# A change to a kernel

A Trainium2 kernel in raw Bass. Each change is traced through the code before it is run; then its result is given, and at the end why.

## The inputs

From the reference program:

~~~python
D_MODEL = 1024
BATCH = 1
SEQ = 512
DEPTH = 1
MIX_W = 1024
CONV_K = 3
CONV_GROUPS = 8
N_HEADS = 16
HEAD_DIM = 64
N_KV = 4
HPG = N_HEADS // N_KV
KV_W = N_KV * HEAD_DIM
L_CMP = 32
STRIDE_CMP = 16
CMP_HIDDEN = 128
L_SEL = 64
N_SEL_BLOCKS = 16
WINDOW = 512
Q_BLOCK = 16
CHUNK = 128
GM_GROUPS = 8
GM_GW = MIX_W // GM_GROUPS
N_BRANCH = 3
EPS = 1e-6
NEG = -1e30
A_OFF = 0
A_COLS = 4 * MIX_W
B_OFF = A_OFF + A_COLS
B_COLS = 2 * MIX_W + 6 * KV_W + 3 * N_HEADS
C_OFF = B_OFF + B_COLS
C_COLS = 3 * MIX_W
G_OFF = C_OFF + C_COLS
G_COLS = N_BRANCH * D_MODEL
IN_COLS = G_OFF + G_COLS
_first_inputs = first_inputs
_narrow_inputs = first_inputs
N_META = 16
BLOCK_Q = 128
SB_HEADS = 4
SP_HEADS = 4
IDX_HEADS = 8
IDX_DIM = 32
TOPK_MAX = 256
DF_HEADS = 4
N_BUCKETS = 32
MAX_DISTANCE = 128
N_BIAS_HEADS = SP_HEADS + DF_HEADS
D_FF = 2816
CONV_WIDTH = 3
NEG_INF = -1e30
SB_W = SB_HEADS * HEAD_DIM
SP_W = SP_HEADS * HEAD_DIM
DF_W = DF_HEADS * 2 * HEAD_DIM
D_IN = sum(SPLITS)
def setup_inputs(seed=0):
    out = dict(first_inputs(seed))
    for name, value in second_inputs(seed + 1).items():
        if name != "x":
            out[name + "_2"] = value
    for name, value in third_inputs(seed + 2).items():
        if name != "x":
            out[name + "_3"] = value
    return out
def setup_inputs(seed=0):
    import zlib
    import numpy as np
    out = dict(_drawn_inputs(seed))
    spreads = {}
    factors = {'lam_k1_2': 4.607,
     'norm_mix_g_3': 2.684,
     'fox_q_norm_g_3': 2.842,
     'fox_k_norm_g_3': 10.315,
     'conv_norm_g_3': 4.849,
     'conv_norm_b_3': 12.338,
     'norm_ffn_g_3': 3.605,
     'ffn_dw_b_3': 2.993}
    for name, (base, spread) in spreads.items():
        noise = np.random.default_rng([zlib.crc32(name.encode()), seed]).standard_normal(out[name].shape)
        drawn = base * np.exp(spread * noise) if base else spread * noise
        out[name] = __import__('jax').numpy.asarray(drawn.astype(out[name].dtype))
    for name, factor in factors.items():
        out[name] = (out[name] * factor).astype(out[name].dtype)
    return out
~~~

## The kernel

This version passes the check below. Parts that the changes do not touch are left out, as marked.

~~~python
import math
from contextlib import ExitStack, contextmanager
import numpy as np
import concourse.bass as bass
from concourse import mybir
F32 = mybir.dt.float32
F32R = mybir.dt.float32r
ALU = mybir.AluOpType
ACT = mybir.ActivationFunctionType
AX_X = mybir.AxisListType.X
P = 128
D = 1024
KT = D // P
S = 512
# ... lines 15 to 68 left out
    def tile(self, t, T, rows=P):
        return self.hi[0:rows, t, 0:T], self.lo[0:rows, t, 0:T]
class WeightStream:
# ... lines 72 to 85 left out
        at = first + c
# ... lines 87 to 92 left out
    def round(self, act, first, c, r=0, per=0):
        at = first + c
# ... lines 95 to 99 left out
        act.activation(self.hi[:, at % CUT, :], self.raw[:, at % RAW, :], ACT.Copy).then_inc(self.hi_done, 1)
    def rest(self, pool, first, c, r=0, per=0):
        at = first + c
# ... lines 103 to 129 left out
        cols = slice(half * w, (half + 1) * w)
# ... lines 131 to 135 left out
class Phase:
    def __init__(self, steps, tiles, act_step=None, dve_step=None, act_links=0, dve_links=0, parts=None):
        self.steps, self.tiles, self.act_step, self.dve_step, self.parts = steps, tiles, act_step, dve_step, parts
        self.act_links, self.dve_links, self.cuts = act_links, dve_links, 0 if parts is None else 1
        self.per_step = sum((ks + KT - 1) // KT for _, ks, _ in tiles)
# ... lines 141 to 143 left out
def project_phases(nc, ws, phases, n, w, unroll, scratch=()):
    for number, ph in enumerate(phases):
        ph.first = ws.take(ph.per_step * ph.steps)
        ph.per = ph.per_step * unroll
        ph.base = sum(e.steps for e in phases[:number])
        ph.act_base = sum(e.steps * e.act_links for e in phases[:number])
        ph.dve_base = sum(e.steps * (e.dve_links + e.cuts) for e in phases[:number])
        assert ph.per % CUT == 0 or ph.steps <= 2 * unroll
        assert number == 0 or phases[number - 1].steps % unroll == 0
        assert ph.parts is None or number == len(phases) - 1
    with stage(nc, "act_done", "step_done", "act_link", "dve_link", "rest_done") as (sems, sbuf, psum, begin):
# ... lines 155 to 169 left out
        def _(pool):
            for ph in phases:
                def ahead(r, count, _):
                    at = Round(ph.first, r, ph.per)
                    for u in range(count):
                        for c in range(u * ph.per_step, (u + 1) * ph.per_step):
                            ws.rest(pool, *at.args(c + AHEAD))
                        if ph.parts is not None:
# ... lines 178 to 183 left out
        def _(pe):
            for ph in phases:
                def multiply(r, count, start):
                    at = Round(ph.first, r, ph.per)
                    for u in range(count):
# ... lines 189 to 191 left out
                        for j, (source, ks, rows) in enumerate(ph.tiles):
# ... lines 193 to 203 left out
        def _(act):
            for ph in phases:
                def finish(r, count, start):
                    at = Round(ph.first, r, ph.per)
                    for u in range(count):
# ... lines 209 to 211 left out
                        if ph.act_step is not None:
                            act.wait_ge(ws.used, ph.first + (i + 1) * ph.per_step)
                            chain = Chain(act, act_link, ph.act_base + i * ph.act_links)
                            last = ph.act_step(act, chain, i, lambda j: out_of(u, j), {k: v[:, u] for k, v in tmp.items()})
                            last.then_inc(step_done if ph.dve_step is None else act_done, 1)
                            assert chain.n == ph.act_links
                rounds(act, ph.steps, unroll, finish)
        if any(ph.dve_step is not None for ph in phases):
            @block.vector
            def _(dve):
                for ph in phases:
                    def finish(r, count, start):
                        for u in range(count):
                            i = r * unroll + u
                            if ph.act_step is not None:
# ... lines 227 to 229 left out
                            if ph.parts is not None and not start:
                                dve.wait_ge(rest_done, (r - 1) * unroll + u + 1)
                            chain = Chain(dve, dve_link, ph.dve_base + i * (ph.dve_links + ph.cuts))
                            last = ph.dve_step(dve, chain, i, lambda j: out_of(u, j), {k: v[:, u] for k, v in tmp.items()})
                            if ph.parts is not None:
# ... lines 235 to 288 left out
def rms_norm(nc, k, A, source, T, n, w, gain, shift=None, halves=None, dest=None):
    with stage(nc, "squared", "summed", "mean_done", "root_done", "scale_done", "spread", "loaded", "scaled", "full_done", "hi_done", "lo_done", "added") as (sems, sbuf, psum, begin):
# ... lines 291 to 305 left out
        def _(act):
# ... lines 307 to 312 left out
            if halves is not None:
                for t in range(KT):
                    act.wait_ge(scaled, t + 1)
                    if shift is not None:
                        act.activation(full[:, t % 4, :], full[:, t % 4, :], ACT.Identity, bias=shift(t)).then_inc(full_done, 1)
                        act.wait_ge(full_done, t + 1)
                    act.activation(halves.hi[:, t, 0:T], full[:, t % 4, :], ACT.Copy).then_inc(hi_done, 1)
        @block.gpsimd
        def _(pool):
            if halves is not None:
# ... lines 323 to 345 left out
        def _(dve):
# ... lines 347 to 353 left out
            dve.reciprocal(scale[:, 0], scale[:, 1]).then_inc(scale_done, 1)
# ... lines 355 to 358 left out
            for t in range(KT):
                if halves is not None and t >= 4:
# ... lines 361 to 366 left out
                if dest is not None:
# ... lines 368 to 373 left out
            if dest is None:
# ... lines 375 to 401 left out
def paced(*spans):
    marks = []
    for lane, (weights, begin, end) in enumerate(spans):
        at, total = 0.0, sum(weights)
# ... lines 406 to 413 left out
        for _ in program:
# ... lines 415 to 433 left out
    def __init__(self, at, opens, closes, ks, products, act=None, dve=None, store=None, act_after=0, dve_after=0):
        self.at, self.opens, self.closes, self.ks, self.products = at, opens, closes, ks, products
        self.act, self.dve, self.store, self.act_after, self.dve_after = act, dve, store, act_after, dve_after
class Dense(Lane):
    def __init__(self, sem, psum, ws, units, chunks):
# ... lines 439 to 443 left out
        self.slots = sum(unit.ks for unit in units) + 1
        self.weights = [1] * self.slots
        assert sum(len(unit.opens) for unit in units) == chunks == sum(unit.closes for unit in units)
# ... lines 447 to 452 left out
        for u, unit in enumerate(units):
            before = self.takes[u - 2] if u >= 2 else 0
            self.takes.append(before + (unit.act is not None) + (unit.dve is not None))
# ... lines 456 to 459 left out
    def turn(self, k, unit):
# ... lines 461 to 472 left out
    def sp(self, sp):
        def finish(u):
            if self.units[u].store is not None:
# ... lines 476 to 478 left out
        for u, unit in enumerate(self.units):
            for k in range(unit.ks):
                if self.turn(k, unit):
# ... lines 482 to 490 left out
    def pool(self, pool):
        for u, unit in enumerate(self.units):
            for k in range(unit.ks):
                if self.turn(k, unit):
# ... lines 495 to 500 left out
    def pe(self, pe):
        for u, unit in enumerate(self.units):
# ... lines 503 to 516 left out
    def act(self, act):
        def finish(u):
            if self.units[u].act is not None:
# ... lines 520 to 522 left out
        for u, unit in enumerate(self.units):
            for k in range(unit.ks):
                if self.turn(k, unit):
# ... lines 526 to 534 left out
    def dve(self, dve):
        def finish(u):
            if self.units[u].dve is not None:
# ... lines 538 to 540 left out
        for u, unit in enumerate(self.units):
# ... lines 542 to 551 left out
def feature_units(ws, at, source, n, w, act=None, dve=None, store=None, ready=None, act_after=0, dve_after=0):
    def unit(half):
        cols = slice(half * w, (half + 1) * w)
        def products(pe, slot, k, acc):
            block = slice(k * P, (k + 1) * P)
            x_hi, x_lo = source(k)
            if ready is not None and half == 0:
# ... lines 559 to 561 left out
        def taker(take):
            return None if take is None else lambda eng, acc: take(eng, half, acc[:, 0:w])
# ... lines 564 to 569 left out
        rows = min(P, tok - t * P)
        cols = slice(t * P, t * P + rows)
# ... lines 572 to 582 left out
class HeadNorm(Lane):
    def __init__(self, sem, sbuf, psum, k, A, heads, dim, n, w, rows=P, gains=None):
        self.k, self.A, self.heads, self.dim, self.n, self.w, self.rows, self.gains = k, A, heads, dim, n, w, rows, gains
# ... lines 586 to 596 left out
        self.weights = [1] * self.slots
# ... lines 598 to 600 left out
        rows = self.A["rows_of_halves" if self.per == 2 else "rows_of_tiles"]
        sp.dma_start(self.to_rows[:, :], rows[0:self.groups, 0:len(self.heads) * P]).then_inc(self.loaded, 16)
        yield
    def act(self, act):
        for i, (tile, _) in enumerate(self.heads):
# ... lines 606 to 635 left out
    def dve(self, dve):
        for _ in self.heads:
# ... lines 638 to 643 left out
        dve.reciprocal(self.scale[:, 0], self.scale[:, 1]).then_inc(self.inverted, 1)
        yield
        if self.gains is not None:
            dve.wait_ge(*self.gains)
        yield
        for i, (tile, gain) in enumerate(self.heads):
            dve.wait_ge(self.spread, i + 1)
            dve.scalar_tensor_tensor(self.flat(tile), self.flat(tile), gain, self.wide[0:self.rows, :, 0:self.w], ALU.mult, ALU.mult
                                     ).then_inc(self.done, 1)
            yield
class Part:
    def __init__(self, q, keys, table, values, gate=None, extra=None, penalty=None):
        self.q, self.keys, self.table, self.values = q, keys, table, values
        self.gate, self.extra, self.penalty = gate, extra, penalty
        self.nq, self.nk = q.shape[1], keys.shape[1]
        self.blocks = [(c, min(P, self.nk - c)) for c in range(0, self.nk, P)]
class PairAttend(Lane):
    ITEMS, TURN, WEIGH = 4, 3, 4
    def __init__(self, sem, sbuf, psum, k, groups, wide, longest, tables=None, score_sets=1):
        self.k, self.groups, self.tables, self.sets, self.longest = k, groups, tables, score_sets, longest
        self.items, self.of = [], []
        for g, (members, out) in enumerate(groups):
            for m, item in enumerate(members):
                self.items.append(item)
# ... lines 668 to 674 stand in the diff
        self.scores_ready, self.max_ready, self.exp_done = sem("scores_ready"), sem("max_ready"), sem("exp_done")
        self.row_inverted, self.weights_ready, self.turned = sem("row_inverted"), sem("weights_ready"), sem("turned")
        self.turned_read, self.weighted, self.out_read = sem("turned_read"), sem("weighted"), sem("out_read")
        self.biased, self.first_weighed, self.built = sem("biased"), sem("first_weighed"), sem("built")
        self.probs = sbuf("probs", [P, 2 * self.ITEMS, longest])
        self.bias_sum = sbuf("bias_sum", [P, longest]) if self.penalties_to[N] else None
        self.probs_t = sbuf("probs_t", [P, 4, 512])
        self.low = sbuf("low", [P, 2 * self.ITEMS, 1])
        self.row_sum = sbuf("row_sum", [P, 2 * self.ITEMS, 1])
        self.row_inv = sbuf("row_inv", [P, 2 * self.ITEMS, 1])
        self.scores = psum("scores", [P, 2 * score_sets, 1024 if wide else 512])
        self.turn = psum("turn", [P, 512])
# ... lines 687 to 692 stand in the diff
        return self.scores[0:self.items[i][m].nq, 2 * (i % self.sets) + m, c:e]
    def pool(self, pool):
        if self.tables is not None:
            build, firsts = self.tables
            for s in range(self.slots):
                if s == 0:
                    build(pool, 0).then_inc(self.built, 1)
                if s >= 1 and s - 1 in firsts and firsts.index(s - 1) + 1 < len(firsts):
                    n = firsts.index(s - 1) + 1
                    if n >= 2:
                        pool.wait_ge(self.max_ready, 2 * firsts[n - 1])
                    build(pool, n).then_inc(self.built, 1)
                yield
    def pe(self, pe):
        N = len(self.items)
        def scores(i):
            a, b, _ = self.items[i]
            if i >= self.sets:
                pe.wait_ge(self.max_ready, 2 * (i - self.sets + 1))
            pieces = [(c, min(a.nk, c + 512)) for c in range(0, a.nk, 512)]
            for c, e in pieces:
                for m, part in ((0, a), (1, b)):
                    last = pe.matmul(self.score_at(i, m, c, e), part.q, part.keys[:, c:e], start=True, stop=part.extra is None)
                    if e == a.nk and part.extra is None:
                        last.then_inc(self.scores_ready, 1)
            if a.extra is not None:
                for c, e in pieces:
                    for m, part in ((0, a), (1, b)):
                        last = pe.matmul(self.score_at(i, m, c, e), part.extra[0][:, 0:part.nq], part.extra[1][:, c:e], start=False, stop=True)
                        if e == a.nk:
# ... lines 723 to 734 stand in the diff
            g, opens, closes = self.of[i]
            pe.wait_ge(self.turned_read, self.turns_to[i + 1])
            if opens and g >= 1:
                pe.wait_ge(self.out_read, g)
            for n, (c, kb) in enumerate(a.blocks):
                for m, part in ((0, a), (1, b))[:1 if joined else 2]:
                    rows = slice(0, P) if joined else slice(m * HD, (m + 1) * HD)
                    last = pe.matmul(self.out_acc[rows, 0:part.nq], part.values[n], self.probs_t[0:kb, 2 * (i % 2) + m, n * part.nq:(n + 1) * part.nq],
                                     start=opens and n == 0, stop=closes and n == len(a.blocks) - 1)
            last.then_inc(self.weighted, 1)
        for s in range(self.slots):
            turns = s - self.TURN if 0 <= s - self.TURN < N else None
            if s < N:
                scores(s)
            if turns is not None:
# ... lines 750 to 765 stand in the diff
                at, table = self.place(i, m), part.table
                if part.penalty is not None:
                    if n_biased >= 1:
                        dve.wait_ge(self.max_ready, 2 * i + m)
                    n_biased += 1
                    dve.tensor_tensor(self.bias_sum[0:part.nq, 0:part.nk], part.table, part.penalty, ALU.add).then_inc(self.biased, 1)
                    dve.wait_ge(self.biased, n_biased)
                    table = self.bias_sum[0:part.nq, 0:part.nk]
                if self.tables is not None and m == 0 and i in self.tables[1]:
                    dve.wait_ge(self.built, self.tables[1].index(i) + 1)
                dve.wait_ge(self.scores_ready, 2 * i + m + 1)
                if m == 0 and i >= self.ITEMS:
                    dve.wait_ge(self.turned, self.turns_to[i - self.ITEMS + 1])
                dve.tensor_tensor_reduce(self.probs[0:part.nq, at, 0:part.nk], self.score_at(i, m, 0, part.nk), table,
                                         1.0, 3e38, ALU.add, ALU.min, self.low[0:part.nq, at, :]).then_inc(self.max_ready, 1)
        def share(i):
# ... lines 782 to 788 stand in the diff
                dve.wait_ge(self.first_weighed, done // 2 + 1)
                dve.scalar_tensor_tensor(rows[0], rows[0], inv[0], rows[1], ALU.mult, ALU.add).then_inc(self.weights_ready, 1)
            else:
                for m, part in ((0, a), (1, b)):
                    gated = () if part.gate is None else (ALU.mult,)
                    dve.tensor_scalar(rows[m], rows[m], inv[m], part.gate, ALU.mult, *gated).then_inc(self.weights_ready, 1)
        for s in range(self.slots):
            if s < N:
                lowest(s)
            if 1 <= s < N + 1:
                invert(s - 1)
                share(s - 1)
            yield
    def act(self, act):
        N = len(self.items)
        def exponential(i, m):
            part, at = self.items[i][m], self.place(i, m)
            rows = self.probs[0:part.nq, at, 0:part.nk]
            act.wait_ge(self.max_ready, 2 * i + m + 1)
            act.activation(rows, rows, ACT.Exp, bias=self.low[0:part.nq, at, :], scale=-1.0,
                           accum_out=self.row_sum[0:part.nq, at, :]).then_inc(self.exp_done, 1)
        def read_turned(i, m):
            part, n = self.items[i][m], self.turns_to[i] + m
            act.wait_ge(self.turned, n + 1)
# ... lines 813 to 818 stand in the diff
            last = act.activation(to[0:rows, 0:len(full) * part.nq], self.turn[0:rows, 0:len(full) * part.nq], ACT.Copy)
            for b, (c, kb) in enumerate(rest, len(full)):
                cols = slice(b * part.nq, (b + 1) * part.nq)
                last = act.activation(to[0:kb, cols], self.turn[0:kb, cols], ACT.Copy)
            last.then_inc(self.turned_read, 1)
        for s in range(self.slots):
            turns = s - self.TURN if 0 <= s - self.TURN < N else None
            done = s - self.WEIGH - 1
            if done >= 0 and self.of[done][2]:
                g = self.of[done][0]
                out = self.groups[g][1]
                act.wait_ge(self.weighted, done + 1)
                act.activation(out, self.out_acc[:, 0:out.shape[1]], ACT.Copy).then_inc(self.out_read, 1)
            if turns is not None:
# ... lines 833 to 839 stand in the diff
            yield
def tiles_of(buffer, n, w, offset=0):
    return lambda t: buffer[:, t, offset:offset + n * w]
def tile_at(buffer, i, n, w, offset=0):
    return buffer[:, bass.ds(i, 1), offset:offset + n * w].rearrange("p a (n w) -> p (a n) w", n=n)
def merge(nc, k, ws, h, branches, merged, n, w, opens=True, out=None):
    def phase(number, y, ks, rows, bias_at):
        first, last = opens and number == 0, number == len(branches) - 1
        def gate(act, chain, i, acc, tmp):
            bias = 0.0 if bias_at is None else k.vec[:, bass.ds(bias_at + i, 1)]
            return act.activation(tmp["gate"], acc(0), ACT.Sigmoid, bias=bias)
        def combine(dve, chain, i, acc, tmp):
            if first:
                return dve.tensor_tensor(tile_at(merged, i, n, w), tmp["gate"], acc(1), ALU.mult)
            chain.link(dve.tensor_tensor(tmp["gate"], tmp["gate"], acc(1), ALU.mult))
            return dve.tensor_tensor(tile_at(merged, i, n, w), tile_at(merged, i, n, w), tmp["gate"], ALU.add)
        parts = None
        if out is not None and last:
            parts = (lambda i, tmp, u: tile_at(merged, i, n, w), lambda i: tile_at(out.hi, i, n, w), lambda i: tile_at(out.lo, i, n, w))
        return Phase(KT, [(h, KT, P), (y, ks, rows)], gate, combine, dve_links=0 if first else 1, parts=parts)
    phases = [phase(number, *branch) for number, branch in enumerate(branches)]
    project_phases(nc, ws, phases, n, w, 4 if n == 1 else 2, scratch=[("gate", [n, w])])
def feed_forward(nc, k, ws, conv_w, conv_b, h, x, off, n, w):
    T, U = n * w, 2
    with ExitStack() as ctx:
# ... lines 865 to 867 left out
        with stage(nc, "gate_copied", "conv_done", "silu_done", "step_done", "dve_link", "rest_done") as (sems, sbuf, psum, begin):
# ... lines 869 to 907 left out
            def _(act):
                def finish(r, count, start):
                    at = Round(first, r, per)
                    for u in range(count):
# ... lines 912 to 915 left out
                        act.activation(gate_pad[:, u, 2:2 + T].rearrange("p (n w) -> p n w", n=n), acc[:, u, 0, :, 0:w],
                                       ACT.Copy).then_inc(gate_copied, 1)
# ... lines 918 to 948 left out
def copies(dest, n, w, scale=1.0, at=0):
    return lambda act, chain, i, acc, tmp: act.activation(tile_at(dest, i + at, n, w), acc(0), ACT.Copy, scale=scale)
class Opening(Lane):
# ... lines 952 to 971 left out
        self.weights = [1] * self.slots
# ... lines 973 to 1025 left out
        for _ in range(KT + 1):
# ... lines 1027 to 1058 left out
    def dve(self, dve):
# ... lines 1060 to 1071 left out
        dve.reciprocal(self.scale[:, 0], self.scale[:, 1]).then_inc(self.inverted, 1)
# ... lines 1073 to 1076 left out
        b_ada = self.k.col("b_ada")
        dve.tensor_tensor(ada[:, 0:2 * KT], ada[:, 0:2 * KT], b_ada[:, 0:2 * KT], ALU.add).then_inc(self.ada_done, 1)
        dve.wait_ge(self.ada_done, 1)
        dve.scalar_tensor_tensor(ada[:, KT:2 * KT], ada[:, KT:2 * KT], 1.0, self.k.col("g_pre"), ALU.add, ALU.mult).then_inc(self.ada_done, 1)
# ... lines 1081 to 1105 left out
class GateScale(Lane):
# ... lines 1107 to 1109 left out
        self.weights = [1] * self.slots
# ... lines 1111 to 1116 left out
    def dve(self, dve):
# ... lines 1118 to 1124 left out
        dve.tensor_tensor(ada[:, 2 * KT:], ada[:, 2 * KT:], o.k.col("b_ada")[:, 2 * KT:], ALU.add).then_inc(self.gate_done, 1)
        dve.wait_ge(self.gate_done, 1)
        dve.tensor_tensor(ada[:, 2 * KT:], ada[:, 2 * KT:], o.k.col("g_post"), ALU.mult).then_inc(self.gate_done, 1)
        yield
def conv_mixer(nc, k, ws, h, y):
    cw, cb = k.at("conv_w"), k.at("conv_b")
    def ahead(act, chain, i, acc, tmp):
        act.activation(tmp["xin"], acc(2), ACT.Copy)
# ... lines 1133 to 1193 left out
class SiluCut(Lane):
# ... lines 1195 to 1199 left out
        self.weights = [1] * self.slots
    def act(self, act):
        for t in range(KT + 1):
            if t < KT:
                act.activation(self.z[:, t, :], self.z[:, t, :], ACT.Silu).then_inc(self.opened, 1)
            if t >= 1:
                act.wait_ge(self.full_done, t)
                act.activation(self.out.hi[:, t - 1, :], self.o[:, t - 1, :], ACT.Copy).then_inc(self.hi_done, 1)
# ... lines 1208 to 1228 left out
def gated_units(k, ws, at, h, source, gate, merged, i, opens, link, links, bias=None, ready=None):
# ... lines 1230 to 1237 left out
    return (feature_units(ws, at, h, 1, S, act=open_gate, act_after=3)
            + feature_units(ws, at + 1, source, 1, S, dve=combine, dve_after=1, ready=ready))
def sparse_mixer(nc, k, A, ws, b, const, halves, h, branch, merged):
# ... lines 1241 to 1243 left out
    with ExitStack() as ctx:
# ... lines 1245 to 1248 left out
        with nc.sbuf_tensor(f"kv_cmp_{nc.next_id()}", [P, 2 * NKV, S], F32) as kv:
            def query(i):
                return lambda act, piece, acc: act.activation(q[:, i, :], acc, ACT.Copy, scale=Q_SCALE)
# ... lines 1252 to 1255 left out
            def first_half(i):
                return lambda act, piece, acc: spread(lambda out, a: act.activation(out, a, ACT.Copy), i, 0, acc)
# ... lines 1258 to 1275 left out
        project(nc, ws, NKV, [(h, KT, P)], 1, S,
                lambda act, chain, i, acc, tmp: split(lambda out, a: act.activation(out, a, ACT.Copy), i, 0, acc),
                lambda dve, chain, i, acc, tmp: split(dve.tensor_copy, i, 1, acc), unroll=4)
        def take(act, t, rows, p, acc):
            if p < 2:
                return act.activation(v_tok[0:rows, t, p * 2 * P:(p + 1) * 2 * P], acc, ACT.Copy)
# ... lines 1282 to 1288 left out
        with phase(nc) as (sem, sbuf_of, psum):
# ... lines 1290 to 1325 left out
            def keep(i):
                return lambda act, piece, acc: act.activation(z[:, i, :], acc, ACT.Copy)
# ... lines 1328 to 1341 left out
class Mix(Lane):
# ... lines 1343 to 1354 left out
        self.weights = [0.1] + [1] * self.chunks + [2] * self.chunks + [1] * (KT + 1)
# ... lines 1356 to 1370 left out
        for _ in range(1 + self.chunks):
# ... lines 1372 to 1376 left out
    def dve(self, dve):
# ... lines 1378 to 1387 left out
        for t in range(self.chunks):
            tile = self.v_tok[:, t, :]
            dve.wait_ge(self.root_done, t + 1)
            chain.add(dve.reciprocal(self.root[:, t, 0:1], self.root[:, t, 1:2]))
# ... lines 1392 to 1400 left out
        for _ in range(1 + 2 * self.chunks):
# ... lines 1402 to 1416 left out
        self.weights = [1] * self.slots
# ... lines 1418 to 1425 left out
def gmlp_mixer(nc, k, A, ws, h, y):
    chunks, pairs = S // P, MIX // (2 * P)
    with phase(nc) as (sem, sbuf, psum):
# ... lines 1429 to 1446 left out
        dense.weights = [0.5] * (values_of * KT) + [1] * (dense.slots - values_of * KT)
        mix = Mix(sem, sbuf, psum, A, v_tok, lambda dve, t: dense.wait_unit(dve, values_of - chunks + t))
        def both(dve, i):
# ... lines 1450 to 1454 left out
        gated = Gated(sem, tiles, lambda i: opened[:, i % 2, :], both)
# ... lines 1456 to 1487 left out
class Stick(Lane):
    def __init__(self, sem, sbuf, psum, k, A, qm, fm, v_tok):
        self.k, self.A, self.qm, self.fm, self.v_tok = k, A, qm, fm, v_tok
        self.units = [(head, half) for head in range(4) for half in range(N2)]
        self.kbs = {half: [kb for kb in reversed(range(QT2)) if kb * P < (half + 1) * W2] for half in range(N2)}
        self.steps = [(u, head, half, kb) for u, (head, half) in enumerate(self.units) for kb in self.kbs[half]]
        self.U = len(self.units)
        self.of_unit = [[i for i, step in enumerate(self.steps) if step[0] == u] for u in range(self.U)] + [[]]
        self.spans_to = [sum(len(self.spans(v)) for v in range(u)) for u in range(self.U + 1)]
        self.steps_to = [sum(len(self.of_unit[v]) for v in range(u)) for u in range(self.U + 1)]
        self.cum_of = {half: [n for n in range(1, len(kbs) - 1) if len(kbs) < QT2 or n >= 2] for half, kbs in self.kbs.items()}
        self.cums_to = [sum(len(self.cum_of[half]) for _, half in self.units[:u]) for u in range(self.U + 1)]
        self.loaded, self.hidden = sem("loaded"), sem("hidden")
        self.scores_ready, self.masked_done, self.abs_done = sem("scores_ready"), sem("masked_done"), sem("abs_done")
        self.exp_done, self.log_done, self.relu_done, self.soft_done = sem("exp_done"), sem("log_done"), sem("relu_done"), sem("soft_done")
# ... lines 1503 to 1505 left out
        self.before = sbuf("before", list(A["before"].shape))
# ... lines 1507 to 1515 left out
        self.slots = len(self.of_unit[0]) + 1 + sum(n + 2 for n in self.long) + 1
        self.weights = [1] * self.slots
    def window(self, half, kb):
        c = half * W2 - kb * P + 256
# ... lines 1520 to 1529 left out
    def pe(self, pe):
        def score(i):
            u, head, half, kb = self.steps[i]
# ... lines 1533 to 1535 left out
            pe.matmul(self.scores[0:ROWS2[kb], i % 2, 0:W2], self.fm[rows, SB_K + head // 2, kb * P:kb * P + ROWS2[kb]],
                      self.qm[rows, SB_Q + head // 2, half * W2:(half + 1) * W2], start=True, stop=True).then_inc(self.scores_ready, 1)
        def add_up(i):
            u, head, half, kb = self.steps[i]
            r, blocks = ROWS2[kb], self.kbs[half]
            n = blocks.index(kb)
# ... lines 1542 to 1547 left out
            else:
                above = [(ROWS2[kb], self.soft[0:ROWS2[kb], kb, :]) for kb in blocks[:n]]
            for j, (rows, part) in enumerate(above):
                pe.matmul(self.sums[0:r, 0:W2], self.k.ones[0:rows, 0:r], part, start=j == 0, stop=False)
            pe.matmul(self.sums[0:r, 0:W2], self.k.later[0:r, 0:r], self.soft[0:r, kb, :], start=not above, stop=True).then_inc(self.sums_ready, 1)
        def weigh(u):
# ... lines 1554 to 1558 left out
            for i in self.of_unit[u]:
                kb = self.steps[i][3]
                last = pe.matmul(self.out[base:base + HD, 0:W2], self.v_tok[0:ROWS2[kb], kb, SB_V + head * HD:SB_V + (head + 1) * HD],
                                 self.masked[0:ROWS2[kb], u % 2, kb, :], start=i == self.of_unit[u][0], stop=i == self.of_unit[u][-1])
# ... lines 1563 to 1580 left out
    def pool(self, pool):
        for _ in range(len(self.of_unit[0]) + 1):
            yield
        for u in range(self.U):
            half = self.units[u][1]
            blocks, first = self.kbs[half], self.steps_to[u]
            for j, n in enumerate(self.cum_of[half]):
                pool.wait_ge(self.soft_done, first + n + 1)
                total = self.cum[:, (n + 1) % 2, :]
                if j == 0:
                    if u >= 1:
                        pool.wait_ge(self.sums_ready, first)
                    ins = pool.tensor_tensor(total, self.soft[:, blocks[n - 1], :], self.soft[:, blocks[n], :], ALU.add)
                    if n == 2:
                        ins.then_inc(self.cum_part, 1)
                        pool.wait_ge(self.cum_part, u // N2 + 1)
                        rest = ROWS2[blocks[0]]
                        ins = pool.tensor_tensor(total[0:rest, :], total[0:rest, :], self.soft[0:rest, blocks[0], :], ALU.add)
                else:
                    pool.wait_ge(self.cum_done, self.cums_to[u] + j)
                    ins = pool.tensor_tensor(total, self.cum[:, n % 2, :], self.soft[:, blocks[n], :], ALU.add)
# ... lines 1602 to 1606 left out
    def act(self, act):
        scale = HD ** -0.5
        def size(i):
            u, head, half, kb = self.steps[i]
            r = ROWS2[kb]
# ... lines 1612 to 1614 left out
            act.activation(self.log_part[0:r, u % 2, kb, :], self.scores[0:r, i % 2, 0:W2], ACT.Abs, scale=scale).then_inc(self.abs_done, 1)
        def exps(u):
            act.wait_ge(self.abs_done, self.steps_to[u + 1])
            for r, span in self.spans(u):
                part = self.log_part[0:r, u % 2, span, :]
                act.activation(part, part, ACT.Exp, scale=-1.0).then_inc(self.exp_done, 1)
        def logs(u):
            act.wait_ge(self.exp_done, self.spans_to[u + 1])
# ... lines 1623 to 1630 left out
        def copy_out(u):
# ... lines 1632 to 1634 left out
            act.activation(self.qm[rows, SB_Q + head // 2, half * W2:(half + 1) * W2], self.out[rows, 0:W2], ACT.Copy).then_inc(self.out_copied, 1)
# ... lines 1636 to 1657 left out
    def dve(self, dve):
        scale = HD ** -0.5
        def mask(i):
            u, head, half, kb = self.steps[i]
            r = ROWS2[kb]
# ... lines 1663 to 1665 left out
            dve.scalar_tensor_tensor(self.masked[0:r, u % 2, kb, :], self.scores[0:r, i % 2, 0:W2], scale, self.hide[0:r, self.window(half, kb)],
                                     ALU.mult, ALU.add).then_inc(self.masked_done, 1)
        def soften(u):
# ... lines 1669 to 1671 left out
            for n, (r, span) in enumerate(self.spans(u)):
# ... lines 1673 to 1676 left out
            for i in self.of_unit[u]:
                _, head, half, kb = self.steps[i]
                r = ROWS2[kb]
                dve.tensor_tensor(self.soft[0:r, kb, :], self.soft[0:r, kb, :], self.before[0:r, self.window(half, kb)],
                                  ALU.mult).then_inc(self.soft_done, 1)
        def exponent(i):
            u, head, half, kb = self.steps[i]
            r = ROWS2[kb]
            dve.wait_ge(self.sums_ready, i + 1)
            dve.tensor_tensor(self.masked[0:r, u % 2, kb, :], self.masked[0:r, u % 2, kb, :], self.sums[0:r, 0:W2],
# ... lines 1687 to 1705 left out
class TopKeys(Lane):
    def __init__(self, sem, sbuf, psum, k, fm, penalty):
# ... lines 1708 to 1722 left out
        self.weights = [1]
        for blocks in self.pairs:
            self.weights += [1] * len(self.jobs_of(blocks)) + [1] + [4] * self.rounds + [1]
# ... lines 1726 to 1728 left out
    def jobs_of(self, blocks):
        return [i for i, job in enumerate(self.jobs) if job[0] in blocks]
    def pe(self, pe):
        for t in range(QT2):
            last = pe.transpose(self.dots[0:ROWS2[t], 0, t * 8:(t + 1) * 8], self.fm[32:40, IX_K, t * P:t * P + ROWS2[t]], self.k.ident[32:40, 32:40])
        last.then_inc(self.weights_turned, 1)
        yield
        for number, blocks in enumerate(self.pairs):
            for i in self.jobs_of(blocks):
# ... lines 1738 to 1749 left out
    def act(self, act):
        act.wait_ge(self.weights_turned, 1)
        full = QT2 - 1
        act.activation(self.w_tok[:, 0:full, :], self.dots[:, 0, 0:full * 8].rearrange("p (t j) -> p t j", j=8), ACT.Copy).then_inc(self.weights_copied, 1)
        act.activation(self.w_tok[0:ROWS2[full], full, :], self.dots[0:ROWS2[full], 0, full * 8:QT2 * 8], ACT.Copy).then_inc(self.weights_copied, 1)
        for copy in range(1, 4):
            act.activation(self.fm[copy * 32:copy * 32 + 32, IX_K, :], self.fm[0:32, IX_K, :], ACT.Copy).then_inc(self.spread, 1)
        yield
        for number, blocks in enumerate(self.pairs):
            for i in self.jobs_of(blocks):
# ... lines 1760 to 1767 left out
    def dve(self, dve):
        chains = [Chain(dve, link) for link in self.links]
        yield
        for number, blocks in enumerate(self.pairs):
            t0 = blocks[0]
            def part(t, extra=0):
                return self.scores[0:ROWS2[t], t - t0, 0:self.keys_of(t) + extra]
            for i in self.jobs_of(blocks):
# ... lines 1776 to 1790 left out
            dve.wait_ge(self.added, self.jobs_of(blocks)[-1] + 1)
            for t in blocks:
# ... lines 1793 to 1796 left out
            for n in range(self.rounds):
                for t in blocks:
                    chains[t - t0].after()
                    chains[t - t0].add(dve.max(self.tops[0:ROWS2[t], t - t0, :], part(t, 8)))
                if n == self.full_rounds:
                    for t in blocks:
                        chains[t - t0].after()
                        chains[t - t0].add(dve.memset(self.tops[0:ROWS2[t], t - t0, self.rest:8], PAD))
                for t in blocks:
# ... lines 1806 to 1808 left out
            for t in blocks:
# ... lines 1810 to 1812 left out
class BiasTables(Lane):
    def __init__(self, sem, sbuf, psum, k, A, scratch, table, neg_lam, q_sp, q_df, subln):
# ... lines 1815 to 1829 left out
        self.turn = psum("turn", [P, 2, 512])
        self.slots = 13
        self.weights = [1] * self.slots
# ... lines 1833 to 1847 left out
    def pe(self, pe):
        pe.wait_ge(self.lam_ready, 1)
        pe.matmul(self.turn[:, 0, 0:2], self.k.ones, self.prod[:, :], start=True, stop=True).then_inc(self.lam_summed, 1)
# ... lines 1851 to 1853 left out
        for i, (a, e) in enumerate(self.row_parts):
            pe.matmul(self.turn[0:8, i, 0:e - a], self.by_bucket[:, :], self.bucket[:, a:e], start=True, stop=True).then_inc(self.rows_ready, 1)
# ... lines 1856 to 1858 left out
        for head in range(8):
# ... lines 1860 to 1864 left out
            for i in range(2):
                last = pe.matmul(self.turn[:, i, 0:TAB // 2], self.k.mirror, self.flipped[:, head % 2, i * TAB // 2:(i + 1) * TAB // 2],
# ... lines 1867 to 1869 left out
    def act(self, act):
        act.wait_ge(self.lam_summed, 1)
        act.activation(self.lam_e[:, :], self.turn[:, 0, 0:2], ACT.Exp).then_inc(self.lam_exp, 1)
        yield
        for i, (a, e) in enumerate(self.row_parts):
            act.wait_ge(self.rows_ready, i + 1)
            act.activation(self.bias_rows[:, a:e], self.turn[0:8, i, 0:e - a], ACT.Copy).then_inc(self.rows_copied, 1)
# ... lines 1877 to 1879 left out
        for head in range(8):
            act.wait_ge(self.turned, head + 1)
            act.activation(self.table[:, head, :].rearrange("p (a b) -> p a b", a=2), self.turn[:, :, 0:TAB // 2], ACT.Copy).then_inc(self.turned_copied, 1)
            yield
    def dve(self, dve):
        lam = self.k.col("lam")
        dve.tensor_tensor(self.prod[:, :], lam[:, 0:2], lam[:, 2:4], ALU.mult).then_inc(self.lam_ready, 1)
        dve.tensor_scalar(self.q_sp, self.k.col("q_norm_sp"), Q_SCALE, None, ALU.mult).then_inc(self.scaled, 1)
        dve.tensor_scalar(self.q_df, self.k.col("q_norm_df"), Q_SCALE, None, ALU.mult).then_inc(self.scaled, 1)
        dve.tensor_scalar(self.subln, self.k.col("subln_df"), 1.0 - LAM_INIT, None, ALU.mult).then_inc(self.scaled, 1)
# ... lines 1890 to 1895 left out
class GateStore:
# ... lines 1897 to 1902 left out
    def units(self, ws, at, h):
        c, ring = self.chunks, self.RING
        self.chunks += 1
        def act(act, half, acc):
            if half == 0 and c >= ring:
                act.wait_ge(self.stored[c % ring], 16 * (c // ring))
            return act.activation(self.tiles[:, c % ring, half * self.w:(half + 1) * self.w], acc, ACT.Copy)
        def store(sp):
            sp.dma_start(self.gates[self.first + c], self.tiles[:, c % ring, :]).then_inc(self.stored[c % ring], 16)
        return feature_units(ws, at, h, self.n, self.w, act=act, store=store)
# ... lines 1913 to 1920 left out
        self.slots, self.weights = 1, [1]
# ... lines 1922 to 1924 left out
class Cut(Lane):
# ... lines 1926 to 1929 left out
        self.weights = [1] * self.slots
    def act(self, act):
        for full, hi, lo, wait in self.tiles:
            if wait is not None:
                act.wait_ge(*wait)
            act.activation(hi, full, ACT.Copy).then_inc(self.hi_done, 1)
            yield
    def dve(self, dve):
        yield
        for i, (full, hi, lo, _) in enumerate(self.tiles):
# ... lines 1940 to 1945 left out
        for i, (full, hi, lo, _) in enumerate(self.tiles):
# ... lines 1947 to 1950 left out
class Merge(Lane):
# ... lines 1952 to 1962 left out
        self.weights = [1] * self.slots
# ... lines 1964 to 2014 left out
    def act(self, act):
# ... lines 2016 to 2021 left out
        def cut(i):
            act.wait_ge(self.full_done, (i + 1) * self.n)
            act.activation(self.out.hi[:, i, :], self.full[:, i % 2], ACT.Copy).then_inc(self.hi_done, 1)
# ... lines 2025 to 2064 left out
def second_attention(nc, k, A, ws, h, qm, subln, scratch):
    n, w = N2, W2
    with ExitStack() as ctx:
# ... lines 2068 to 2097 left out
        with phase(nc) as (sem, sbuf, psum):
# ... lines 2099 to 2102 left out
            norm = HeadNorm(sem, sbuf, psum, k, A, [(queries(SP_Q + i), small[:, 1:2]) for i in range(2)] + [(tiles(SP_K + i), k.col("k_norm_sp")) for i in range(2)]
# ... lines 2104 to 2107 left out
        for t in range(QT2):
            nq, nk = ROWS2[t], min((t + 1) * P, T2)
# ... lines 2110 to 2174 left out
    at = np.concatenate([[0], np.cumsum(widths)])
    part = lambda i: w[:, at[i]:at[i + 1]]
# ... lines 2177 to 2201 left out
        self.weights = [1] * self.slots
# ... lines 2203 to 2226 left out
        self.weights = [1] * self.slots
# ... lines 2228 to 2257 left out
class Hgrn(Lane):
# ... lines 2259 to 2274 left out
        self.last = sbuf("last", [P, 2, CHUNKS])
# ... lines 2276 to 2278 left out
        self.update = psum("update", [P, 2, 512])
        self.out = psum("out", [P, 512])
        self.slots = HG * (len(LEVELS) + 1) + 1
        self.weights = [4, 1, 1, 2, 1, 3, 1] * HG + [4]
# ... lines 2283 to 2287 left out
    def pe(self, pe):
# ... lines 2289 to 2303 left out
        def turn(head):
# ... lines 2305 to 2343 left out
    def act(self, act):
        NL = len(LEVELS)
        def copy_out(head):
            act.wait_ge(self.out_ready, head + 1)
            act.activation(self.hq[0:HG_V, head, :], self.out[0:HG_V, :], ACT.Copy).then_inc(self.out_copied, 1)
        for head in range(HG):
# ... lines 2350 to 2356 left out
            for l in range(NL):
# ... lines 2358 to 2365 left out
                if l == 3:
# ... lines 2367 to 2369 left out
                    act.activation(self.kd_tok[:, :, :], self.turn_acc[:, :, :], ACT.Copy).then_inc(self.turned_copied, 1)
# ... lines 2371 to 2458 left out
class ConvNorm(Lane):
# ... lines 2460 to 2467 left out
        self.weights = [1] * self.slots
# ... lines 2469 to 2497 left out
    def dve(self, dve):
# ... lines 2499 to 2511 left out
        dve.reciprocal(self.scale[:, 0, :], self.scale[:, 1, :]).then_inc(self.inverted, 1)
# ... lines 2513 to 2518 left out
class ForgetSums(Lane):
    def __init__(self, sem, sbuf, k, A, ff, sums, rows, gain):
        self.k, self.A, self.ff, self.sums, self.rows, self.gain = k, A, ff, sums, rows, gain
# ... lines 2522 to 2526 left out
        self.weights = [1] * self.slots
# ... lines 2528 to 2543 left out
    def dve(self, dve):
        dve.tensor_scalar(self.gain, self.k.col("fox_q_norm"), Q_SCALE, None, ALU.mult).then_inc(self.scaled, 1)
# ... lines 2546 to 2563 left out
        self.weights = [1] * self.slots
# ... lines 2565 to 2570 left out
class PackedMerge(Lane):
# ... lines 2572 to 2583 left out
        self.weights = [1] * self.slots
    def blocks(self):
# ... lines 2586 to 2631 left out
    def act(self, act):
# ... lines 2633 to 2638 left out
        def cut(i):
            act.wait_ge(self.full_done, i + 1)
            act.activation(self.out.hi[:, i, :], self.full[:, i % 2], ACT.Copy).then_inc(self.hi_done, 1)
# ... lines 2642 to 2676 left out
def third_mixer(nc, k, A, ws, b, halves, gates):
# ... lines 2678 to 2680 left out
    with ExitStack() as ctx:
# ... lines 2682 to 2721 left out
        with phase(nc) as (sem, sbuf, psum):
# ... lines 2723 to 2730 left out
            head_norm = HeadNorm(sem, sbuf, psum, k, A, [(hq[0:HG_V, head, :], k.col("hgrn_norm")[0:HG_V]) for head in range(HG)], HG_V, 1, S, rows=HG_V)
            conv_norm = ConvNorm(sem, sbuf, psum, k, conv)
            def both(dve, head):
                dve.wait_ge(head_norm.done, head + 1)
                dense.wait_unit(dve, head)
            gated = GateHeads(sem, hq, silu, both)
# ... lines 2737 to 2790 left out
    at = np.concatenate([[0], np.cumsum(widths)])
    part = lambda i: w[:, at[i]:at[i + 1]]
# ... lines 2793 to 2807 left out
class Consts:
# ... lines 2809 to 2812 left out
    def col(self, name):
# ... lines 2814 to 2831 left out
        k.ones, k.ident, k.mirror, k.later = c("ones"), c("ident"), c("mirror"), c("later")
# ... lines 2833 to 2853 left out
def tiled(w, cols=P):
# ... lines 2855 to 2874 left out
    at = 0
# ... lines 2876 to 2923 left out
    places, parts, at = {}, [], 0
# ... lines 2925 to 2953 left out
    cols = lambda a, n: w[:, a:a + n]
# ... lines 2955 to 2987 left out
~~~

## The check

Each version is built for the chip and then run in the instruction-level simulator with its race detector on. The run must end, and the outputs must be finite and agree with the reference within bounds. A version can fail by a data race, a semaphore race, a deadlock, NaN or inf, wrong values, a read of memory that it has not written, or a refusal by the build. The simulator fills memory that was never written with NaN and refuses most reads of bytes that still belong to an earlier tile. The race detector takes semaphore waits and drains, with what follows from them, as order. Queue order serves between TensorE's matmuls and transposes, except in the row-tile case below; on another engine it does not order a compute instruction's write after an earlier compute instruction's read, whatever the distance. It also counts as data races, when nothing orders them, two engines on one PSUM bank and 32-partition quadrant, reads included; two matmuls from different row tiles of one tiling mode into one bank and quadrant; and two Pool instructions in which different Q7 cores both read or both write the same 16 partitions, the cores being counted from each operand's start partition. A wait on an engine's compute instruction covers its earlier compute instructions. Most reads of SBUF or PSUM bytes last written under another tensor's name are refused, padding included.

## Change 1, to the kernel above

~~~diff
--- before.py
+++ after.py
@@ -668,7 +668,10 @@
                 self.of.append((g, m == 0, m == len(members) - 1))
         N = len(self.items)
         self.last_of = [max(i for i in range(N) if self.of[i][0] == g) for g in range(len(groups))]
-        turns = [1 if joined else 2 for _, _, joined in self.items]
+        self.at_once = [not joined and 2 * len(a.blocks) * a.nq <= 512 and len(set(kb for _, kb in a.blocks)) == 1 for a, _, joined in self.items]
+        turns = [1 if joined or once else 2 for (_, _, joined), once in zip(self.items, self.at_once)]
+        weights = [1 if joined else 2 for _, _, joined in self.items]
+        self.weights_to = [sum(weights[:i]) for i in range(N + 1)]
         self.turns_to = [sum(turns[:i]) for i in range(N + 1)]
         self.penalties_to = [sum(part.penalty is not None for a, b, _ in self.items[:i] for part in (a, b)) for i in range(N + 1)]
         self.joined_to = [sum(joined for _, _, joined in self.items[:i]) for i in range(N + 1)]
@@ -687,6 +690,8 @@
         self.out_acc = psum("out_acc", [P, 512])
         self.slots = N + self.WEIGH + 1
         self.weights = [item[0].nk for item in self.items] + [P] * (self.WEIGH + 1)
+    def two_turns(self, i):
+        return self.turns_to[i + 1] - self.turns_to[i] == 2
     def place(self, i, m):
         return 2 * (i % self.ITEMS) + m
     def score_at(self, i, m, c, e):
@@ -723,12 +728,14 @@
                             last.then_inc(self.scores_ready, 1)
         def turn(i, m):
             part, n = self.items[i][m], self.turns_to[i] + m
-            pe.wait_ge(self.weights_ready, n + 1)
+            pe.wait_ge(self.weights_ready, self.weights_to[i + 1] if self.at_once[i] else self.weights_to[i] + m + 1)
             if n >= 1:
                 pe.wait_ge(self.turned_read, n)
-            for b, (c, kb) in enumerate(part.blocks):
-                last = pe.transpose(self.turn[0:kb, b * part.nq:(b + 1) * part.nq], self.probs[0:part.nq, self.place(i, m), c:c + kb],
-                                    self.k.ident[0:part.nq, 0:part.nq])
+            for both in range(2 if self.at_once[i] else 1):
+                for b, (c, kb) in enumerate(part.blocks):
+                    col = (both * len(part.blocks) + b) * part.nq
+                    last = pe.transpose(self.turn[0:kb, col:col + part.nq], self.probs[0:part.nq, self.place(i, m + both), c:c + kb],
+                                        self.k.ident[0:part.nq, 0:part.nq])
             last.then_inc(self.turned, 1)
         def weigh(i):
             a, b, joined = self.items[i]
@@ -750,16 +757,15 @@
                 turn(turns, 0)
             if 0 <= s - self.WEIGH < N:
                 weigh(s - self.WEIGH)
-            if turns is not None and not self.items[turns][2]:
+            if turns is not None and self.two_turns(turns):
                 turn(turns, 1)
             yield
     def dve(self, dve):
         N = len(self.items)
         def invert(i):
-            for m in range(2):
-                nq, at = self.items[i][m].nq, self.place(i, m)
-                dve.wait_ge(self.exp_done, 2 * i + m + 1)
-                dve.reciprocal(self.row_inv[0:nq, at, :], self.row_sum[0:nq, at, :]).then_inc(self.row_inverted, 1)
+            nq, at = self.items[i][0].nq, self.place(i, 0)
+            dve.wait_ge(self.exp_done, 2 * i + 2)
+            dve.reciprocal(self.row_inv[0:nq, at:at + 2, 0], self.row_sum[0:nq, at:at + 2, 0]).then_inc(self.row_inverted, 1)
         def lowest(i):
             n_biased = self.penalties_to[i]
             for m, part in ((0, self.items[i][0]), (1, self.items[i][1])):
@@ -782,7 +788,7 @@
             a, b, joined = self.items[i]
             rows = [self.probs[0:part.nq, self.place(i, m), 0:part.nk] for m, part in ((0, a), (1, b))]
             inv = [self.row_inv[0:part.nq, self.place(i, m), :] for m, part in ((0, a), (1, b))]
-            dve.wait_ge(self.row_inverted, 2 * i + 2)
+            dve.wait_ge(self.row_inverted, i + 1)
             if joined:
                 done = 2 * self.joined_to[i]
                 dve.tensor_scalar(rows[1], rows[1], inv[1], b.gate, ALU.mult, ALU.mult).then_inc(self.first_weighed, 1)
@@ -813,6 +819,11 @@
             if m == 0 and i >= 2:
                 act.wait_ge(self.weighted, i - 1)
             rows = part.blocks[0][1]
+            if self.at_once[i]:
+                cols = len(part.blocks) * part.nq
+                act.activation(self.probs_t[0:rows, 2 * (i % 2):2 * (i % 2) + 2, 0:cols], self.turn[0:rows, 0:2 * cols].rearrange("p (m c) -> p m c", m=2),
+                               ACT.Copy).then_inc(self.turned_read, 1)
+                return
             full = [b for b in part.blocks if b[1] == rows]
             rest = part.blocks[len(full):]
             to = self.probs_t[:, 2 * (i % 2) + m, :]
@@ -833,7 +844,7 @@
                 read_turned(turns, 0)
             if s < N:
                 exponential(s, 0)
-            if turns is not None and not self.items[turns][2]:
+            if turns is not None and self.two_turns(turns):
                 read_turned(turns, 1)
             if s < N:
                 exponential(s, 1)
~~~

### Trace

1. Hunks in order.
   - `__init__` adds `at_once`, builds `turns` from it, and adds `weights_to`, which counts `weights_ready` increments.
   - `two_turns` is a new helper.
   - PE `turn` gets a new `weights_ready` target, and a loop `both` puts two parts' transposes into the PSUM bank `turn`.
   - The PE slot loop calls the second turn only under `two_turns`.
   - DVE `invert` becomes one reciprocal over two columns of `row_sum`/`row_inv`, with one `row_inverted` increment.
   - DVE `share` waits for `i + 1`.
   - ACT `read_turned` gets one copy from `turn` into two planes of `probs_t`.
   - The ACT slot loop follows `two_turns`.

2. Python names. Local `weights` is a list; `self.weights` is assigned later from `item[0].nk` and is not disturbed. The inner generator `set(kb for _, kb in a.blocks)` has its own `_`, and `joined` stays the tuple's third field. `two_turns(i)` is true exactly for items that are neither joined nor at once. Slot and yield counts are unchanged, so pacing against other lanes keeps its shape.

3. Does `weights_to` match what `share` increments? A joined item increments `first_weighed` once and `weights_ready` once. Otherwise the loop over `(0, a), (1, b)` increments `weights_ready` twice. Take items as: 0 at once, 1 two turns, 2 joined, 3 at once. Then `weights_to` = 0, 2, 4, 5, 7 and `turns_to` = 0, 1, 3, 4, 5. Turn 0 waits for 2. The turns of item 1 wait for 3 and 4, item 2 waits for `4 + 0 + 1` = 5, and item 3 waits for 7. Each target is the increment of the last row block that the transposes read, so the transpose of plane m=1 inside `turn(i, 0)` is covered as well.

4. Bank `turn`. It is `[P, 512]` fp32, 2 KiB, one bank. With nq = 128 and two blocks, `col` runs 0, 128, then (2+0)*128 = 256, 384, ending at 512. With three blocks, 2*3*128 = 768 > 512 and the item is not at once. With one short block of kb = 31 and nq = 128, the columns are 0 and 128 on partitions 0 to 30. Every write stays in the bank.

5. Can a transpose overwrite data that ACT has yet to read? For item 3, n = 4 and `pe.wait_ge(self.turned_read, n)` waits for all four earlier reads. ACT increments `turned_read` once for an at-once item and once per `read_turned` otherwise, so the counts 1, 3, 4, 5 agree with `turns_to`. ACT itself waits for `turned >= n + 1`, which the last of the 2*len(blocks) transposes raises. The PSUM page says TensorE completes in program order, so that one increment covers the earlier transposes. PE and ACT therefore never share the bank at one time.

6. Row tiles. All transposes of one turn read `probs[0:part.nq, ...]` from partition 0, with the same nq and the same identity slice, so they use one row tile. Items with another nq are kept apart by the `turned_read` wait. The fp32 transposes overwrite disjoint columns; clearing written bits keeps the data, as the PSUM page states, and nothing accumulates in this bank.

7. Do a and b have equal nq and nk? `turn` now uses a's nq and blocks for both. `scores` writes a.nk columns for both parts, and `weigh` walks `a.blocks` for both. The copy-out reads `self.out_acc[:, 0:out.shape[1]]` on all 128 partitions, and the two halves are filled by part.nq columns each, so a and b must have the same width. The b plane therefore has the geometry that a's indices give it, and `invert` with `items[i][0].nq` covers b's rows too.

8. ACT copy. The input is `turn[0:rows, 0:2*cols]` viewed as `[rows, 2, cols]`, with cols = len(blocks)*nq <= 256. The output is `probs_t[0:rows, 2*(i%2):2*(i%2)+2, 0:cols]`, the same shape, in fp32 and with partitions in dim 0. Equality of all kb means that every column read has rows 0 to kb-1 written by the transposes, so nothing unwritten is read. `weigh` then reads plane `2*(i%2)+m`, columns `n*nq:(n+1)*nq`, which are exactly the bytes written.

9. Is `probs_t` still in use when the copy writes it? Item 4 writes planes 0 and 1, last read by `weigh(2)`. ACT waits for `weighted >= 3`, the increment of `weigh(2)`, before this early return, since `m == 0`. Both planes are covered because that increment sits on the last matmul. On the consumer side, `weigh(i)` waits for `turned_read >= turns_to[i+1]`.

10. Merged reciprocal. The operand `row_sum[0:nq, at:at+2, 0]` is a `[nq, 2]` unit-step SBUF pattern. `at` is `2 * (i % 4)`, at most 6, so at+2 <= 8 fits the `2 * ITEMS` planes. Both accumulators are written before `exp_done` reaches 2i+2, and each exponential increments once. `share` waits for `row_inverted >= i + 1`: values 1, 2, ..., N against one increment per invert. The only printed wait on this semaphore is that one.

11. Reuse of `row_inv` by item i. DVE queue order does not protect the scalar reads of `share(i-4)`. But `invert(i)` waits for `exp_done >= 2i+2`; ACT raised that after `max_ready >= 2i+1`, which DVE raised after `share(i-4)` in slot i-3. The chain orders write after read. ACT's rewrite of `row_sum` waits for `max_ready` in the same way, after the reciprocal of item i-4 in DVE's stream.

12. Reuse of `probs`. `lowest(i)` waits for `turned >= turns_to[i-3]`. For i = 4 with item 0 at once this is 1, and that increment comes after both planes are transposed. Plane m=1 needs no further wait.

13. Deadlock? Take slot s = 6. PE issues scores(6), turn(3, 0), weigh(2). Turn 3 needs `share(3)`, issued in DVE slot 4, which needs exp_done 8 from ACT slot 3. ACT slot 3 needs only item 0's turns and item 3's max. DVE slot 6 needs the turns of item 2, from PE slot 5. Every dependency points to an earlier slot or earlier in the same one. At the start, slot 0 has no turn and no invert. At the last slots, turns end at s = N+2 and weighs at N+3, within N+5 slots. The stronger exp_done wait asks for nothing later than ACT slot i, which `share(i)` already needed.

14. A mixed boundary: a two-turn item after an at-once one. In PE slot order, turn(i, 0), weigh(i-1), turn(i, 1): weigh(i-1) waits for `turns_to[i]`, which ACT has given before reading turn (i, 0). The second turn waits for `turned_read >= turns_to[i]+1`, raised by `read_turned(i, 0)` in the same slot. ACT's `exponential(s, 0)` lies after that read, so no cycle forms.

15. Weighing. No fault was found. The riskiest new access is the one ACT copy of both planes out of `turn`; it is closed by `last.then_inc(self.turned, 1)` after both transposes and by the `weights_to[i + 1]` wait before them. The remaining doubt lies in unprinted uses of the renumbered counts. The forecast is that the version passes.

Verdict before the run: it passes the check (chance of passing: 93 in 100).

### Result

The version passed the check. It also gave the right result on a Trainium2 chip.

## Why change 1 passed

A near version failed with a data race:

~~~text
RaceCondition: Single-core race (core 0)
READ(probs_1611) without proper synchronization with prior op WRITE(probs_1611) which is DVE instruction #98, but this READ is only synchronized with DVE instructions through #97.
[cut]
~~~

From that version to this one:

~~~diff
--- before.py
+++ after.py
@@ -671,4 +671,6 @@
         self.at_once = [not joined and 2 * len(a.blocks) * a.nq <= 512 and len(set(kb for _, kb in a.blocks)) == 1 for a, _, joined in self.items]
         turns = [1 if joined or once else 2 for (_, _, joined), once in zip(self.items, self.at_once)]
+        weights = [1 if joined else 2 for _, _, joined in self.items]
+        self.weights_to = [sum(weights[:i]) for i in range(N + 1)]
         self.turns_to = [sum(turns[:i]) for i in range(N + 1)]
         self.penalties_to = [sum(part.penalty is not None for a, b, _ in self.items[:i] for part in (a, b)) for i in range(N + 1)]
@@ -727,5 +729,5 @@
         def turn(i, m):
             part, n = self.items[i][m], self.turns_to[i] + m
-            pe.wait_ge(self.weights_ready, n + 1)
+            pe.wait_ge(self.weights_ready, self.weights_to[i + 1] if self.at_once[i] else self.weights_to[i] + m + 1)
             if n >= 1:
                 pe.wait_ge(self.turned_read, n)
~~~

The easiest break is the count that PE waits for before the transposes. An at-once item is transposed by a single `turn(i, 0)` call, while `share(i)` still raises `weights_ready` twice, once for each row block. Turn counts and weight counts therefore part at the first such item.

This version keeps `weights_to` apart from `turns_to` and waits for `self.weights_to[i + 1]` when `at_once[i]` holds. Item 0 at once gives a wait for 2, so both planes of `probs` are scaled before either is read.

The near version waited for `n + 1` with `n` taken from `turns_to`: 1 for that item, and i + 1 instead of 2i + 2 if all earlier items are at once too. Its message reports a READ of `probs_1611` ordered with DVE only through #97, while DVE #98 wrote it. Likely #98 is the second `dve.tensor_scalar` in `share`, and the read is the transpose of plane m + 1; the message names neither.

The rule, from the check, is that a wait on an engine's compute instruction covers its earlier compute instructions, not the next one. Sharing a slot is no order between engines. The `max_ready` wait in `scores(i + 3)`, just before `turn(i, 0)`, reaches past `share(i)` only when `score_sets` is 1 and item i + 3 exists; with two sets it stops at `lowest(i + 1)`, which DVE issues before `share(i)`. The rest of the handshake counts once per turn: `turned` and `turned_read` rise once for an at-once item, as `turns_to` says.

The trace in hindsight. Step 3 decided it: its counts 0, 2, 4, 5, 7 against 0, 1, 3, 4, 5 recount correctly, and its targets 2, 3, 4, 5 and 7 are the last increments needed. That is the very place where the near version raced. 

Step 7 is an inference: that a and b share nq and nk is drawn from the copy-out width and from `a.blocks` in `weigh`, while the lines that build the items are left out. The pass supports it for the shapes run. The pass also settles step 15's doubt about unprinted uses of the renumbered counts. The chip result is a separate run and was right as well.

To carry over. When several semaphore-counted turns are merged into one, recount each semaphore on its own: a wait indexed by turns is too low if the producer still increments once per part.
